# A change to a kernel

A Trainium2 kernel in Tile. Each change is traced through the code before it is run; then its result is given, and at the end why.

## The inputs

From the reference program:

~~~python
D_MODEL = 2048
BATCH = 1
SEQ = 512
DEPTH = 1
HEAD_DIM = 64
A_Q_HEADS = 12
A_KV_HEADS = 4
A_GROUP = A_Q_HEADS // A_KV_HEADS
WINDOW = 128
BLOCK = 128
B_HEADS = 12
C_HEADS = 4
C_HEAD_DIM = 128
MEM_TOKENS = 256
N_BRANCHES = 3
A_WIDTH = A_Q_HEADS * HEAD_DIM
A_KV_WIDTH = A_KV_HEADS * HEAD_DIM
B_WIDTH = B_HEADS * HEAD_DIM
C_WIDTH = C_HEADS * C_HEAD_DIM
EPS = 1e-6
NEG = -1e30
IN_SIZES = (A_WIDTH, A_KV_WIDTH, A_KV_WIDTH, A_WIDTH,
            B_WIDTH, B_WIDTH, B_WIDTH, B_WIDTH, B_HEADS,
            C_WIDTH, C_WIDTH,
            N_BRANCHES * D_MODEL)
IN_WIDTH = sum(IN_SIZES)
IN_OFFSETS = tuple(int(o) for o in np.cumsum(IN_SIZES)[:-1])
kernel_name = "hybrid_swa_fox_memory_gated_block"
_drawn_inputs = setup_inputs
def setup_inputs(seed: int = 0) -> dict:
    key = jax.random.key(seed)
    ks = jax.random.split(key, 20)
    f32 = jnp.float32
    nrm = lambda k, shape: jax.random.normal(k, shape, f32)
    return {
        "x": nrm(ks[0], (BATCH, SEQ, D_MODEL)),
        "mem": nrm(ks[1], (BATCH, MEM_TOKENS, D_MODEL)),
        "norm_gain": 1.0 + 0.02 * nrm(ks[2], (DEPTH, D_MODEL)),
        "mem_norm_gain": 1.0 + 0.02 * nrm(ks[3], (DEPTH, D_MODEL)),
        "w_in": nrm(ks[4], (DEPTH, D_MODEL, IN_WIDTH)) * D_MODEL ** -0.5,
        "b_forget": 3.0 + 0.5 * nrm(ks[5], (DEPTH, B_HEADS)),
        "q_gain_a": 1.0 + 0.02 * nrm(ks[6], (DEPTH, HEAD_DIM)),
        "k_gain_a": 1.0 + 0.02 * nrm(ks[7], (DEPTH, HEAD_DIM)),
        "sinks_a": 0.5 * nrm(ks[8], (DEPTH, A_Q_HEADS)),
        "q_gain_b": 1.0 + 0.02 * nrm(ks[9], (DEPTH, HEAD_DIM)),
        "k_gain_b": 1.0 + 0.02 * nrm(ks[10], (DEPTH, HEAD_DIM)),
        "q_gain_c": 1.0 + 0.02 * nrm(ks[11], (DEPTH, C_HEAD_DIM)),
        "k_gain_c": 1.0 + 0.02 * nrm(ks[12], (DEPTH, C_HEAD_DIM)),
        "w_mem_kv": nrm(ks[13], (DEPTH, D_MODEL, 2 * C_WIDTH)) * D_MODEL ** -0.5,
        "w_branch_a": nrm(ks[14], (DEPTH, A_WIDTH, D_MODEL)) * A_WIDTH ** -0.5,
        "w_branch_b": nrm(ks[15], (DEPTH, B_WIDTH, D_MODEL)) * B_WIDTH ** -0.5,
        "w_branch_c": nrm(ks[16], (DEPTH, C_WIDTH, D_MODEL)) * C_WIDTH ** -0.5,
        "w_out": nrm(ks[17], (DEPTH, D_MODEL, D_MODEL)) * D_MODEL ** -0.5,
    }
def setup_inputs(seed=0):
    import zlib
    import numpy as np
    out = dict(_drawn_inputs(seed))
    spreads = {}
    factors = {'norm_gain': 8.0,
     'mem_norm_gain': 8.0,
     'b_forget': 2.972,
     'q_gain_a': 8.0,
     'k_gain_a': 8.0,
     'sinks_a': 200.0,
     'q_gain_b': 8.0,
     'k_gain_b': 8.0,
     'q_gain_c': 8.0,
     'k_gain_c': 8.0}
    for name, (base, spread) in spreads.items():
        noise = np.random.default_rng([zlib.crc32(name.encode()), seed]).standard_normal(out[name].shape)
        drawn = base * np.exp(spread * noise) if base else spread * noise
        out[name] = __import__('jax').numpy.asarray(drawn.astype(out[name].dtype))
    for name, factor in factors.items():
        out[name] = (out[name] * factor).astype(out[name].dtype)
    return out
~~~

## The kernel

This version passes the check below.

~~~python
import heapq
import itertools
from contextlib import ExitStack
import numpy as np
import concourse.bass as bass
import concourse.tile as tile
from concourse import mybir
from concourse._compat import with_exitstack
from concourse.masks import make_identity
F32 = mybir.dt.float32
F32R = mybir.dt.float32r
AF = mybir.ActivationFunctionType
ALU = mybir.AluOpType
AX = mybir.AxisListType
PSUM = bass.MemoryType.PSUM
P = 128
D = 2048
S = 512
M = 256
KT = D // P
NT = S // P
EPS = 1e-6
NEG = -1e30
QA, KA, VA, ZA = 0, 768, 1024, 1280
QB, KB, VB, ZB, FB = 2048, 2816, 3584, 4352, 5120
QC, ZC, GATE = 5132, 5644, 6156
UK = 2
BOFF = (0, 512, 1024, 896)
BASES_B = (15, 24, 37, 47, 58, 71)
BASES_A = (12, 17.5, 23, 37.5, 43, 48.5, 54, 69, 74, 79, 84, 89)
BASES_C = (12, 22, 38, 48)
@with_exitstack
def tile_hybrid_block(ctx, tc, xT, x, memT, mem, ng, mng, w_in, b_forget, gqa, gka, sinks, gqb, gkb, gqc, gkc,
                      w_mem, w_a, w_b, w_c, w_out, relm, out):
    nc = tc.nc
    ve, ac, po, pe, sy = nc.vector, nc.scalar, nc.gpsimd, nc.tensor, nc.sync
    cp = ctx.enter_context(tc.tile_pool(name="cp", bufs=1))
    wp = ctx.enter_context(tc.tile_pool(name="wp", bufs=2))
    ps = ctx.enter_context(tc.tile_pool(name="ps", bufs=1, space=PSUM))
    def f32(ap):
        return ap.bitcast(F32)
    ident = cp.tile([P, P], F32, name="ident")
    make_identity(nc, ident)
    ngt = cp.tile([P, KT], F32, name="ngt")
    mngt = cp.tile([P, KT], F32, name="mngt")
    ac.dma_start(out=ngt, in_=ng)
    gains = {}
    mhalf = cp.tile([P, 32], F32, name="mhalf")
    po.memset(mhalf, -0.5)
    rstdb = cp.tile([P, S], F32, name="rstdb")
    warm = cp.tile([P, 32], F32, name="warm")
    ac.activation(warm, mhalf, AF.Exp)
    def late_constants():
        sy.dma_start(out=mngt, in_=mng)
        sy.dma_start(out=bfor, in_=b_forget.partition_broadcast(P))
        sy.dma_start(out=nsink, in_=sinks.partition_broadcast(P))
        later(20, lambda: po.tensor_scalar(nsink, nsink, -1.0, None, op0=ALU.mult))
        sy.dma_start(out=relt, in_=relm)
        for name, g, d in (("qa", gqa, 64), ("ka", gka, 64), ("qb", gqb, 64), ("kb", gkb, 64), ("qc", gqc, 128), ("kc", gkc, 128)):
            t = cp.tile([P, 1], F32, name=f"g_{name}")
            for o in range(0, P, d):
                sy.dma_start(out=t[o:o + d, :], in_=g)
            if name[0] == "q":
                t2 = cp.tile([P, 1], F32, name=f"gs_{name}")
                later(20, lambda t=t, t2=t2, d=d: ve.tensor_scalar(t2, t, float(np.float32(d) ** np.float32(-0.5)), None,
                                                                   op0=ALU.mult))
                t = t2
            gains[name] = t
    nsink = cp.tile([P, 12], F32, name="nsink")
    bfor = cp.tile([P, 12], F32, name="bfor")
    relt = cp.tile([P, 256], F32, name="relt")
    rstd = cp.tile([P, NT], F32, name="rstd")
    rstd2 = cp.tile([P, NT], F32, name="rstd2")
    mrstd = cp.tile([P, 2], F32, name="mrstd")
    cq = cp.tile([P, NT, 12], F32, name="cq")
    cdram = nc.dram_tensor("c_rows", (12, S), F32, kind="Internal").ap()
    ah = [cp.tile([P, UK, S], F32R, name=f"ah{i}", tag=f"ah{i}") for i in range(KT // UK)]
    al = [cp.tile([P, UK, S], F32R, name=f"al{i}", tag=f"al{i}") for i in range(KT // UK)]
    ys = {"B": cp.tile([P, 6, S], F32, name="ysB"), "A": cp.tile([P, 6, S], F32, name="ysA"),
          "C": cp.tile([P, 4, S], F32, name="ysC")}
    cnt = [0]
    agenda, seq = [], itertools.count()
    clock = [0.0]
    def at_slot(t, f):
        heapq.heappush(agenda, (t, next(seq), f))
    def later(dt, f):
        at_slot(clock[0] + dt, f)
    def tick():
        clock[0] += 0.5
        while agenda and agenda[0][0] <= clock[0]:
            heapq.heappop(agenda)[2]()
        for c in list(chains):
            c.advance()
    def flush():
        assert not chains
        while agenda:
            heapq.heappop(agenda)[2]()
    chains = []
    free = {"T": 2, "P": 2, "PT": 1, "Q": 3, "KH": 3, "KL": 2, "bias": 2, "cb": 2}
    def release(*names):
        for n in names:
            free[n] += 1
    class Chain:
        def __init__(self, base, steps):
            self.base = base
            self.steps = list(steps)
            chains.append(self)
        def advance(self):
            while self.steps and self.base + self.steps[0][0] <= clock[0]:
                o, takes, f = self.steps[0]
                if any(free[n] < takes.count(n) for n in takes):
                    self.base = clock[0] + 0.5 - o
                    return
                for n in takes:
                    free[n] -= 1
                self.steps.pop(0)
                f()
            if not self.steps:
                chains.remove(self)
    def weights(r0, segs, rows):
        cnt[0] += 1
        if not rows and cnt[0] % 2:
            raw = at.p.tile([P, 2, 512], F32, tag="cb", bufs=2, name=f"raw{cnt[0]}")
        else:
            raw = wp.tile([P, 2, 512], F32, tag="raw", name=f"raw{cnt[0]}")
        n = 0
        for w, c0, cn in segs:
            if rows:
                src = w[r0:r0 + 2 * P, c0:c0 + cn].rearrange("(k p) n -> p k n", p=P)
            else:
                src = w[r0:r0 + P, c0:c0 + 2 * cn].rearrange("p (k n) -> p k n", n=cn)
            sy.dma_start(out=raw[:, :, n:n + cn], in_=src)
            n += cn
        res = []
        for i in range(2):
            hi = wp.tile([P, 512], F32R, tag="whi", bufs=4, name=f"whi{cnt[0]}_{i}")
            lo = wp.tile([P, 512], F32R, tag="wlo", bufs=4, name=f"wlo{cnt[0]}_{i}")
            ac.copy(hi[:, :n], raw[:, i, :n])
            def low(i=i, hi=hi, lo=lo):
                ve.tensor_sub(lo[:, :n], raw[:, i, :n], f32(hi[:, :n]))
            if cnt[0] < 2:
                low()
            else:
                later(0.5 + 0.5 * i, low)
            res.append((hi, lo, n))
        return res
    def psum_pj(name):
        return ps.tile([P, 512], F32, tag="pj", bufs=4, name=name)
    class Stream:
        def __init__(self):
            self.units = []
            self.next_load = 0
            self.loaded = {}
        def add(self, name, segs, kind, act, nkt, evac, pre=None):
            banks = {}
            nu = nkt if kind == "mem" else nkt // UK
            for u in range(nu):
                self.units.append((name, segs, kind, act, evac, pre, u, nu, banks))
        def load(self, i):
            while self.next_load <= min(i, len(self.units) - 1):
                j = self.next_load
                name, segs, kind, act, evac, pre, u, nu, banks = self.units[j]
                if pre is not None and kind != "mem":
                    pre(u)
                if j == 0:
                    self.loaded[j] = first_unit(segs)
                elif kind == "mem":
                    self.loaded[j] = weights(u * P, segs, False)
                    pre(u)
                else:
                    self.loaded[j] = weights(u * UK * P, segs, True)
                self.next_load += 1
        def run(self, i):
            self.load(i + 1)
            name, segs, kind, act, evac, pre, u, nu, banks = self.units[i]
            ws = self.loaded.pop(i)
            xh, xl = act(u)
            last = u == nu - 1
            if kind == "mem":
                work = [(2 * c + t, c, 0, t) for c in range(2) for t in range(2)]
            elif last:
                work = [(b, k, k, b) for b in range(4) for k in range(UK)]
            else:
                work = [(b, k, k, b) for k in range(UK) for b in range(4)]
            todo = {}
            for b, w, k, t in work:
                todo[b] = todo.get(b, 0) + 3
                if u == 0 and b not in banks:
                    banks[b] = psum_pj(f"{name}_{b}")
            fresh = set(banks) if u == 0 else set()
            seqs = []
            for b, w, k, t in work:
                hi, lo, n = ws[w]
                c = slice(t * P, (t + 1) * P)
                if kind == "chan":
                    pb = banks[b]
                    ops = [(hi[:, c], xh[:, k, :]), (hi[:, c], xl[:, k, :]), (lo[:, c], xh[:, k, :])]
                else:
                    pb = banks[b][:, :n]
                    ops = [(xh[:, k, c], hi[:, :n]), (xh[:, k, c], lo[:, :n]), (xl[:, k, c], hi[:, :n])]
                seqs.append([(b, pb, a, m) for a, m in ops])
            if i == 0:
                seqs = [[q[o] for q in seqs[4 * k:4 * k + 4]] for k in range(UK) for o in range(3)]
            done = 0
            for ops in seqs:
                for b, pb, a, m in ops:
                    todo[b] -= 1
                    pe.matmul(pb, a, m, start=b in fresh, stop=last and not todo[b])
                    fresh.discard(b)
                    done += 1
                    if last and not todo[b]:
                        evac(b, banks[b])
                    if done % 3 == 0:
                        tick()
    st = Stream()
    def act_x(u):
        return ah[u], al[u]
    tok = tc.tile_pool(name="tok", bufs=1)
    tokp = tok.__enter__()
    early = tc.tile_pool(name="early", bufs=1)
    earlyp = early.__enter__()
    acc = earlyp.tile([P, UK, S], F32, name="acc")
    def x_part(u, t, k):
        g = ngt[:, u * UK + k:u * UK + k + 1]
        ac.activation(ah[u][:, k, :], t[:, k, :], AF.Copy, scale=g)
        return lambda: ve.scalar_tensor_tensor(out=al[u][:, k, :], in0=t[:, k, :], scalar=g, in1=f32(ah[u][:, k, :]),
                                               op0=ALU.mult, op1=ALU.subtract)
    def first_unit(segs):
        (w, c0, n), = segs
        raw = wp.tile([P, 2, 512], F32, tag="raw", name="raw0")
        t = earlyp.tile([P, UK, S], F32, tag="xraw", bufs=2, name="xraw0")
        res = []
        for k in range(UK):
            sy.dma_start(out=t[:, k, :], in_=xT[k * P:(k + 1) * P, :])
            sy.dma_start(out=raw[:, k, :n], in_=w[k * P:(k + 1) * P, c0:c0 + n])
        for k in range(UK):
            hi = wp.tile([P, 512], F32R, tag="whi", bufs=4, name=f"whi0_{k}")
            lo = wp.tile([P, 512], F32R, tag="wlo", bufs=4, name=f"wlo0_{k}")
            low = x_part(0, t, k)
            ve.tensor_copy(hi[:, :n], raw[:, k, :n])
            ve.tensor_sub(lo[:, :n], raw[:, k, :n], f32(hi[:, :n]))
            low()
            res.append((hi, lo, n))
        later(1, lambda: ac.activation(acc, t, AF.Square))
        return res
    def load_x(u):
        if u == 0:
            return
        t = earlyp.tile([P, UK, S], F32, tag="xraw", bufs=2, name=f"xraw{u}")
        sy.dma_start(out=t, in_=xT[u * UK * P:(u + 1) * UK * P, :].rearrange("(k p) n -> p k n", p=P))
        for k in range(UK):
            x_part(u, t, k)()
        sq = earlyp.tile([P, UK, S], F32, tag="xsq", bufs=2, name=f"xsq{u}")
        def square():
            ac.activation(sq, t, AF.Square)
            po.tensor_tensor(acc, acc, sq, op=ALU.add)
        later(1.5, square)
    def x_norm():
        ones = earlyp.tile([P, 2], F32, name="ones")
        po.memset(ones, 1.0)
        b = sbank("x_ss")
        ve.tensor_tensor(acc[:, 0, :], acc[:, 0, :], acc[:, 1, :], op=ALU.add)
        for t in range(NT):
            pe.matmul(b[:, 2 * t:2 * t + 2], acc[:, 0, t * P:(t + 1) * P], ones, start=(t == 0), stop=(t == NT - 1))
        v = earlyp.tile([P, NT], F32, name="v_x")
        ve.tensor_scalar(v, b[:, :2 * NT].rearrange("p (t c) -> p t c", c=2)[:, :, 0], 1.0 / D, EPS, op0=ALU.mult, op1=ALU.add)
        power(rstd, v, NT)
        later(2, lambda: ve.scalar_tensor_tensor(out=rstd2, in0=rstd, scalar=1.0 / 64, in1=rstd, op0=ALU.mult, op1=ALU.mult))
    def x_rows():
        bb = earlyp.tile([P, NT, P], F32, name="rstd_cols")
        ve.tensor_copy(bb, rstd.unsqueeze(2).to_broadcast([P, NT, P]))
        rb = sbank("rstd_rows")
        for t in range(NT):
            pe.matmul(rb[:, t * P:(t + 1) * P], bb[:, t, :], ident, start=(t == 0), stop=(t == NT - 1))
        ve.tensor_copy(rstdb, rb)
    def power(out_ap, v, n):
        po.tensor_tensor(out_ap, v, mhalf[:, :n], op=ALU.pow)
    def mem_norm(t0):
        ss = earlyp.tile([P, 2, 2], F32, name="ss_m")
        def load(t, c):
            r = earlyp.tile([P, 1024], F32, tag="xtok", bufs=2, name=f"xt{t}{c}")
            sy.dma_start(out=r, in_=mem[t * P:(t + 1) * P, c * 1024:(c + 1) * 1024])
            later(10, lambda: ac.activation(r, r, AF.Square, accum_out=ss[:, t, c:c + 1]))
        def finish():
            v = earlyp.tile([P, 2], F32, name="v_m")
            ve.tensor_tensor(v, ss[:, :, 0], ss[:, :, 1], op=ALU.add)
            ve.tensor_scalar(v, v, 1.0 / D, EPS, op0=ALU.mult, op1=ALU.add)
            power(mrstd, v, 2)
        for k in range(4):
            at_slot(t0 + 6 * k, lambda k=k: load(k // 2, k % 2))
        at_slot(t0 + 32, finish)
    def qk_tile(name, tag, n, bufs):
        return tokp.tile([P, NT, n], F32, tag=tag, bufs=bufs, name=name)
    def normalise(t, nh, hd, name, wait, bare=None):
        n = nh * hd
        r = tokp.tile([P, 3, 8], F32, tag="nr", bufs=4, name=f"nr_{name}")
        ss, v, rs = (r[:, i, :nh] for i in range(3))
        tv = t.rearrange("p (h d) -> p h d", d=hd)
        def square():
            j = tokp.tile([P, 512], F32, tag="sc", bufs=2, name=f"sq_{name}")
            ac.activation(j[:, :n], t, AF.Square)
            later(1, lambda: mean(j))
        def mean(j):
            ve.tensor_reduce(ss, j[:, :n].rearrange("p (h d) -> p h d", d=hd), axis=AX.X, op=ALU.add)
            ve.tensor_scalar(v, ss, 1.0 / hd if bare is None else rstd2[:, bare:bare + 1], EPS, op0=ALU.mult, op1=ALU.add)
            power(rs, v, nh)
        def scale():
            if bare is not None:
                ve.tensor_scalar(rs, rs, rstd[:, bare:bare + 1], None, op0=ALU.mult)
            ve.tensor_tensor(tv, tv, rs.unsqueeze(2).to_broadcast([P, nh, hd]), op=ALU.mult)
        later(wait, square)
        later(wait + 3, scale)
    toks = {}
    def evac_qk(key, tag, n, hd, bufs, scale=rstd, nt=NT, after=None, wait=0.5):
        nh = n // hd
        state = {}
        def f(b, pb, c0=0):
            if after is not None:
                after(b, pb)
            if b == 0:
                state["t"] = tokp.tile([P, nt, n], F32, tag=tag, bufs=bufs, name=f"t_{key}")
            t = state["t"]
            if scale is None:
                ac.copy(t[:, b, :], pb[:, c0:c0 + n])
            else:
                ac.activation(t[:, b, :], pb[:, c0:c0 + n], AF.Copy, scale=scale[:, b:b + 1])
            normalise(t[:, b, :], nh, hd, f"{key}{b}", wait, b if scale is None else None)
            if b == nt - 1:
                toks[key] = t
        return f
    def evac_v(key, nh):
        state = {}
        def f(b, pb, c0=0):
            if b == 0:
                state["v"] = tokp.tile([P, NT, nh, P], F32R, tag="V", bufs=1, name=f"V_{key}")
            v = state["v"]
            n = nh * 64
            src = pb[:, c0:c0 + n].rearrange("p (h d) -> p h d", d=64)
            ac.activation(v[:, b, :, 0:64], src, AF.Copy, scale=rstd[:, b:b + 1])
            ve.scalar_tensor_tensor(out=v[:, b, :, 64:128], in0=src, scalar=rstd[:, b:b + 1],
                                    in1=f32(v[:, b, :, 0:64]), op0=ALU.mult, op1=ALU.subtract)
            if b == NT - 1:
                toks[key] = v
        return f
    fl = cp.tile([P, NT, 12], F32, name="fl")
    def evac_f(b, pb):
        ve.scalar_tensor_tensor(out=fl[:, b, :], in0=pb[:, 384:396], scalar=rstd[:, b:b + 1], in1=bfor,
                                op0=ALU.mult, op1=ALU.add)
        if b == NT - 1:
            later(5, forget)
    def forget():
        def T(n):
            return earlyp.tile([P, NT * 12], F32, name=f"f_{n}")
        xv = fl.rearrange("p t h -> p (t h)")
        a, e, d, r, s, z, q, lf = (T(n) for n in "aedrszql")
        ops = [lambda: ve.scalar_tensor_tensor(out=a, in0=xv, scalar=-1.0, in1=xv, op0=ALU.mult, op1=ALU.max),
               lambda: ac.activation(e, a, AF.Exp, scale=-1.0),
               lambda: None,
               lambda: ve.tensor_scalar(d, e, 2.0, None, op0=ALU.add),
               lambda: ve.reciprocal(r, d),
               lambda: ve.tensor_mul(s, e, r),
               lambda: ve.tensor_mul(z, s, s),
               lambda: ve.tensor_scalar(q, z, 1.0 / 15, None, op0=ALU.mult)]
        for c in (13, 11, 9, 7, 5, 3):
            ops.append(lambda c=c: ve.scalar_tensor_tensor(out=q, in0=q, scalar=1.0 / c, in1=z, op0=ALU.add, op1=ALU.mult))
        ops += [lambda: ve.scalar_tensor_tensor(out=q, in0=q, scalar=1.0, in1=s, op0=ALU.add, op1=ALU.mult),
                lambda: ve.tensor_scalar(d, xv, 0.0, None, op0=ALU.min),
                lambda: ve.scalar_tensor_tensor(out=lf, in0=q, scalar=-2.0, in1=d, op0=ALU.mult, op1=ALU.add)]
        for n, f in enumerate(ops):
            later(0.5 * n, f)
        lfv = lf.rearrange("p (t h) -> p t h", h=12)
        later(11, lambda: forget_rows(lfv))
    def forget_rows(lfv):
        free["T"] -= 1
        later(1, lambda: release("T"))
        tp = tbank("f_tp")
        for t in range(NT):
            pe.transpose(tp[:12, t * P:(t + 1) * P], lfv[:, t, :], ident)
        rows = earlyp.tile([12, S], F32, name="f_rows")
        ve.tensor_copy(rows, tp[:12, :])
        zero = earlyp.tile([12, S], F32, name="f_zero")
        po.memset(zero, 0.0)
        cr = earlyp.tile([12, S], F32, name="f_cum")
        ve.tensor_tensor_scan(cr, rows, zero, 0.0, op0=ALU.add, op1=ALU.add)
        sy.dma_start(out=cdram, in_=cr)
        later(5, lambda: forget_cols(cr))
    def forget_cols(cr):
        free["T"] -= 1
        later(1, lambda: release("T"))
        tq = tbank("f_tq")
        for t in range(NT):
            pe.transpose(tq[:, t * 12:(t + 1) * 12], cr[:, t * P:(t + 1) * P], ident[:12, :12])
        ve.tensor_copy(cq.rearrange("p t h -> p (t h)"), tq[:, :48])
    class Attn:
        pass
    at = Attn()
    def tbank(name):
        return ps.tile([P, 512], F32, tag="T", bufs=2, name=name)
    def sbank(name):
        return ps.tile([P, 512], F32, tag="S", bufs=2, name=name)
    def avbank(name):
        return ps.tile([P, 512], F32, tag="T", bufs=2, name=name)
    def heads_T(t, col, nt, name):
        tb = tbank(name)
        for k in range(nt):
            pe.transpose(tb[:, k * P:(k + 1) * P], t[:, k, col:col + P], ident)
        return tb
    def q_stack(tb, half, g, name, n=S):
        q = at.p.tile([P, S], F32R, tag="Q", bufs=3, name=name)
        r = slice(half * 64, half * 64 + 64)
        ac.activation(q[0:64, :], tb[r, :], AF.Copy, scale=g[r, :])
        later(1, lambda: ve.scalar_tensor_tensor(out=q[64:128, :], in0=tb[r, :], scalar=g[r, :], in1=f32(q[0:64, :]),
                                                 op0=ALU.mult, op1=ALU.subtract))
        return q
    def k_stack(tb, half, g, name):
        kh = at.p.tile([P, S], F32R, tag="KH", bufs=3, name=name)
        kl = at.p.tile([64, S], F32R, tag="KL", bufs=2, name=name + "l")
        r = slice(half * 64, half * 64 + 64)
        ac.activation(kh[0:64, :], tb[r, :], AF.Copy, scale=g[r, :])
        later(1, lambda: ve.scalar_tensor_tensor(out=kl, in0=tb[r, :], scalar=g[r, :], in1=f32(kh[0:64, :]),
                                                 op0=ALU.mult, op1=ALU.subtract))
        ac.activation(kh[64:128, :], tb[r, :], AF.Copy, scale=g[r, :])
        return kh, kl
    def split(dst_hi, dst_lo, src):
        ac.copy(dst_hi, src)
        def low():
            ve.tensor_tensor(dst_lo, src, f32(dst_hi), op=ALU.subtract)
            release("T")
        later(0.5, low)
    def pv_out(av, dst, half, name):
        def copy():
            tmp = tokp.tile([P, 512], F32, tag="sc", bufs=2, name=name)
            ac.copy(tmp[0:64, :], av[64:128, :])
            later(1, lambda: add(tmp))
        def add(tmp):
            ve.tensor_tensor(dst, av[0:64, :], tmp[0:64, :], op=ALU.add)
            release("T")
        later(0.5, copy)
    def scores(dst, q, kh, kl, i, ks):
        qs = slice(i * P, (i + 1) * P)
        pe.matmul(dst, q[:, qs], kh[:, ks], start=True, stop=False)
        pe.matmul(dst, q[0:64, qs], kl[:, ks], start=False, stop=True)
    def scaled(p, den, i):
        ve.reciprocal(den[:, 4 + i:5 + i], den[:, i:i + 1])
        po.tensor_scalar(p, p, den[:, 4 + i:5 + i], None, op0=ALU.mult)
    def head_B(h, kv):
        s = {}
        def s1(i):
            q, kh, kl, v, hv, cb = kv()
            if i == 0:
                s["p"] = at.p.tile([P, 1288], F32, tag="P", bufs=2, name=f"pB{h}")
                s["den"] = at.p.tile([P, 8], F32, tag="den", bufs=2, name=f"denB{h}")
            p, den = s["p"], s["den"]
            o = (0, 128, 384, 768)[i]
            n = (i + 1) * P
            bi = s["b", i]
            sb = sbank(f"sB{h}_{i}")
            scores(sb[:, :n], q, kh, kl, i, slice(0, n))
            pi = p[:, o:o + n]
            nm = at.p.tile([P, 1], F32, tag="nm", bufs=4, name=f"nmB{h}_{i}")
            ve.tensor_tensor_reduce(out=pi, in0=sb[:, :n], in1=bi[:, :n], scale=-1.0, scalar=3.0e38,
                                    op0=ALU.add, op1=ALU.min, accum_out=nm)
            release("bias")
            later(0.5, lambda: ac.activation(pi, pi, AF.Exp, bias=nm, scale=-1.0, accum_out=den[:, i:i + 1]))
            later(2, lambda: scaled(pi, den, i))
        def sb(i):
            n = (i + 1) * P
            bi = at.p.tile([P, S], F32, tag="bias", bufs=2, name=f"biB{h}_{i}")
            po.tensor_scalar(bi[:, :n], kv()[5][:, :n], -1.0, cq[:, i, h:h + 1], op0=ALU.mult, op1=ALU.add)
            po.affine_select(out=bi[:, i * P:n], in_=bi[:, i * P:n], pattern=[[-1, P]], compare_op=ALU.is_ge,
                             fill=NEG, base=0, channel_multiplier=1)
            s["b", i] = bi
        def s2(g):
            p = s["p"]
            if g == 0:
                s["hi"] = at.p.tile([P, 1280], F32R, tag="PH", bufs=1, name=f"phB{h}")
                s["lo"] = at.p.tile([P, 1280], F32R, tag="PL", bufs=1, name=f"plB{h}")
            off = (0, 128, 384, 768)
            grp, o, n = (((0,), 0, 512), ((1, 3), 512, 512), ((2,), 1024, 256))[g]
            tb = tbank(f"ptB{h}_{grp[0]}")
            c = 0
            for j in grp:
                for i in range(j, NT):
                    pe.transpose(tb[:, c:c + P], p[:, off[i] + j * P:off[i] + (j + 1) * P], ident)
                    c += P
            split(s["hi"][:, o:o + n], s["lo"][:, o:o + n], tb[:, :n])
        def s3():
            q, kh, kl, v, hv, cb = kv()
            av = avbank(f"avB{h}")
            for j in range(NT):
                n = S - j * P
                for w, t in enumerate((s["hi"], s["lo"])):
                    pe.matmul(av[:, j * P:], v[:, j, hv, :], t[:, BOFF[j]:BOFF[j] + n],
                              start=(j == 0 and w == 0), stop=(j == NT - 1 and w == 1))
            pv_out(av, ys["B"][(h % 2) * 64:(h % 2) * 64 + 64, h // 2, :], h % 2, f"avsB{h}")
        def done():
            release("Q", "KH", "KL", *(["cb"] if h % 2 else []))
        steps = [(-4, ["bias"], lambda: sb(0)), (-2, ["bias"], lambda: sb(1)), (0, ["P"], lambda: s1(0)),
                 (1, [], lambda: s1(1)), (1.5, ["bias"], lambda: sb(2)), (2.5, ["bias"], lambda: sb(3)),
                 (3, [], lambda: s1(2)), (4, [], lambda: (s1(3), done())),
                 (11, ["T", "PT"], lambda: s2(0)), (12.5, ["T"], lambda: s2(1)),
                 (14, ["T"], lambda: (s2(2), release("P"))), (17, ["T"], lambda: (s3(), release("PT")))]
        return steps
    slopes = np.exp2((np.float32(-8.0) * np.arange(1, 13, dtype=np.float32) / np.float32(12)).astype(np.float32)).astype(np.float32)
    def head_A(h, kv):
        s = {}
        def s1(pr):
            q, kh, kl, v, hv = kv()
            if pr == 0:
                bi = s["bi"] = at.p.tile([P, S], F32, tag="bias", bufs=2, name=f"biA{h}")
                po.tensor_scalar(bi[:, :256], relt, -float(slopes[h]), None, op0=ALU.mult)
                p = at.p.tile([P, 1288], F32, tag="P", bufs=2, name=f"pA{h}")
                s["den"] = at.p.tile([P, 8], F32, tag="den", bufs=2, name=f"denA{h}")
                s["p"] = p[:, :1028].rearrange("p (i k) -> p i k", k=257)
                ve.tensor_copy(s["p"][:, :, 256:257], nsink[:, h:h + 1].unsqueeze(1).to_broadcast([P, NT, 1]))
            bi, den, pv = s["bi"], s["den"], s["p"]
            sb = sbank(f"sA{h}_{pr}").rearrange("p (i k) -> p i k", k=256)
            for i in (2 * pr, 2 * pr + 1):
                c = P if i == 0 else 0
                scores(sb[:, i % 2, c:], q, kh, kl, i, slice(i * P - P + c, i * P + P))
            for i in (2 * pr, 2 * pr + 1):
                c = P if i == 0 else 0
                nm = at.p.tile([P, 1], F32, tag="nm", bufs=4, name=f"nmA{h}_{i}")
                ve.tensor_tensor_reduce(out=pv[:, i, c:256], in0=sb[:, i % 2, c:], in1=bi[:, c:256], scale=-1.0,
                                        scalar=nsink[:, h:h + 1], op0=ALU.add, op1=ALU.min, accum_out=nm)
                later(0.5, lambda i=i, c=c, nm=nm: ac.activation(
                    pv[:, i, c:257], pv[:, i, c:257], AF.Exp, bias=nm, scale=-1.0, accum_out=den[:, i:i + 1]))
                later(2, lambda i=i, c=c: scaled(pv[:, i, c:256], den, i))
        def s2(g):
            pv = s["p"]
            if g == 0:
                s["hi"] = at.p.tile([P, 1280], F32R, tag="PH", bufs=1, name=f"phA{h}")
                s["lo"] = at.p.tile([P, 1280], F32R, tag="PL", bufs=1, name=f"plA{h}")
            tb = tbank(f"ptA{h}_{g}")
            c = 0
            for j in (2 * g, 2 * g + 1):
                pe.transpose(tb[:, c:c + P], pv[:, j, 128:256], ident)
                c += P
                if j < NT - 1:
                    pe.transpose(tb[:, c:c + P], pv[:, j + 1, 0:128], ident)
                    c += P
            o = g * 512
            split(s["hi"][:, o:o + c], s["lo"][:, o:o + c], tb[:, :c])
        def s3():
            q, kh, kl, v, hv = kv()
            av = avbank(f"avA{h}")
            for j in (0, 2, 1, 3):
                n = 256 if j < 3 else 128
                for w, t in enumerate((s["hi"], s["lo"])):
                    pe.matmul(av[:, j * P:j * P + n], v[:, j, hv, :], t[:, j * 256:j * 256 + n],
                              start=(j == 0 and w == 0), stop=(j == 3 and w == 1))
            pv_out(av, ys["A"][(h % 2) * 64:(h % 2) * 64 + 64, h // 2, :], h % 2, f"avsA{h}")
        def done():
            release("Q", "bias", *(["KH", "KL"] if h % 3 == 2 else []))
        return [(0, ["P", "bias"], lambda: s1(0)), (1, [], lambda: (s1(1), done())), (6.5, ["T", "PT"], lambda: s2(0)),
                (8, ["T"], lambda: (s2(1), release("P"))), (11, ["T"], lambda: (s3(), release("PT")))]
    def head_C(h, kv):
        s = {}
        def s1(pr):
            qh, ql, kh, kl, vh, vl = kv()
            if pr == 0:
                p = at.p.tile([P, 1288], F32, tag="P", bufs=2, name=f"pC{h}")
                s["den"] = at.p.tile([P, 8], F32, tag="den", bufs=2, name=f"denC{h}")
                s["p"] = p[:, :1024].rearrange("p (i k) -> p i k", k=M)
            pv, den = s["p"], s["den"]
            sb = sbank(f"sC{h}_{pr}").rearrange("p (i k) -> p i k", k=M)
            for i in (2 * pr, 2 * pr + 1):
                qs = slice(i * P, (i + 1) * P)
                dst = sb[:, i % 2, :]
                pe.matmul(dst, qh[:, qs], kh, start=True, stop=False)
                pe.matmul(dst, qh[:, qs], kl, start=False, stop=False)
                pe.matmul(dst, ql[:, qs], kh, start=False, stop=True)
            nm = at.p.tile([P, 2], F32, tag="nm2", bufs=2, name=f"nmC{h}_{pr}")
            ve.tensor_reduce(nm, sb, axis=AX.X, op=ALU.max, negate=True)
            for i in (2 * pr, 2 * pr + 1):
                later(0.5, lambda i=i: ac.activation(pv[:, i, :], sb[:, i % 2, :], AF.Exp, bias=nm[:, i % 2:i % 2 + 1],
                                                     scale=1.0, accum_out=den[:, i:i + 1]))
                later(2, lambda i=i: scaled(pv[:, i, :], den, i))
        def s2(j):
            pv = s["p"]
            if j == 0:
                s["hi"] = at.p.tile([P, 1280], F32R, tag="PH", bufs=1, name=f"phC{h}")
                s["lo"] = at.p.tile([P, 1280], F32R, tag="PL", bufs=1, name=f"plC{h}")
            tb = tbank(f"ptC{h}_{j}")
            for i in range(NT):
                pe.transpose(tb[:, i * P:(i + 1) * P], pv[:, i, j * P:(j + 1) * P], ident)
            split(s["hi"][:, j * S:(j + 1) * S], s["lo"][:, j * S:(j + 1) * S], tb)
        def s3():
            qh, ql, kh, kl, vh, vl = kv()
            av = avbank(f"avC{h}")
            c = slice(h * P, (h + 1) * P)
            n = 0
            for j in range(2):
                ph, pl = s["hi"][:, j * S:(j + 1) * S], s["lo"][:, j * S:(j + 1) * S]
                for a, m in ((vh[:, j, c], ph), (vh[:, j, c], pl), (vl[:, j, c], ph)):
                    pe.matmul(av, a, m, start=(n == 0), stop=(n == 5))
                    n += 1
            y = ys["C"][:, h, :]
            if ("C", h - h % 2) in ahead:
                later(1, lambda: ve.tensor_tensor(y, av, y, op=ALU.mult))
            else:
                later(1, lambda: ac.copy(y, av))
            later(1, lambda: release("T"))
        def done():
            release("Q", "Q", "KH", "KH")
        return [(0, ["P"], lambda: s1(0)), (1, [], lambda: (s1(1), done())), (6.5, ["T", "PT"], lambda: s2(0)),
                (8, ["T"], lambda: (s2(1), release("P"))), (11, ["T"], lambda: (s3(), release("PT")))]
    def plan(bases, heads):
        t0 = clock[0]
        for base, steps in zip(bases, heads, strict=True):
            Chain(t0 + base, steps)
    def heads_B(part):
        cache = {}
        def prep(pr, which):
            if which == "q":
                cb = at.p.tile([P, 2, S], F32, tag="cb", bufs=2, name=f"cb{part}{pr}")
                for e in range(2):
                    h = part * 6 + 2 * pr + e
                    sy.dma_start(out=cb[:, e, :], in_=cdram[h:h + 1, :].partition_broadcast(P))
                cache[pr, "c"] = cb
            src = toks[f"{which}B{part}"]
            tb = heads_T(src, pr * P, NT, f"t{which}B{part}{pr}")
            f, g = (q_stack, "qb") if which == "q" else (k_stack, "kb")
            cache[pr, which] = [f(tb, e, gains[g], f"{which}B{part}{pr}{e}") for e in range(2)]
            later(1, lambda: release("T"))
        def mk(hl):
            def kv():
                q, k = cache[hl // 2, "q"][hl % 2], cache[hl // 2, "k"][hl % 2]
                return q, k[0], k[1], toks[f"vB{part}"], hl, cache[hl // 2, "c"][:, hl % 2, :]
            pre = [(-11, ["T", "Q", "Q", "cb"], lambda: prep(hl // 2, "q")),
                   (-8, ["T", "KH", "KH", "KL", "KL"], lambda: prep(hl // 2, "k"))] if hl % 2 == 0 else []
            return pre + head_B(part * 6 + hl, kv)
        return [mk(hl) for hl in range(6)]
    def heads_A():
        qc_, kc_ = {}, {}
        def prep_q(h):
            part, pr = h // 6, (h % 6) // 2
            tq = heads_T(toks[f"qA{part}"], pr * P, NT, f"tqA{h}")
            qc_[h // 2] = [q_stack(tq, e, gains["qa"], f"qA{h}{e}") for e in range(2)]
            later(1, lambda: release("T"))
        def prep_k(g):
            tk = heads_T(toks["kA"], (g // 2) * P, NT, f"tkA{g}")
            kc_[g] = k_stack(tk, g % 2, gains["ka"], f"kA{g}")
            later(1, lambda: release("T"))
        def mk(h):
            def kv():
                g = h // 3
                return qc_[h // 2][h % 2], kc_[g][0], kc_[g][1], toks["vA"], g
            pre = [(-7, ["T", "Q", "Q"], lambda: prep_q(h))] if h % 2 == 0 else []
            pre += [(-5, ["T", "KH", "KL"], lambda: prep_k(h // 3))] if h % 3 == 0 else []
            return pre + head_A(h, kv)
        return [mk(h) for h in range(12)]
    def heads_C():
        cache = {}
        def prep_q(h):
            tq = heads_T(toks[f"qC{h // 2}"], (h % 2) * P, NT, f"tqC{h}")
            qh = at.p.tile([P, S], F32R, tag="Q", bufs=3, name=f"qhC{h}")
            ql = at.p.tile([P, S], F32R, tag="Q", bufs=3, name=f"qlC{h}")
            ac.activation(qh, tq, AF.Copy, scale=gains["qc"])
            later(1, lambda: ve.scalar_tensor_tensor(out=ql, in0=tq, scalar=gains["qc"], in1=f32(qh),
                                                     op0=ALU.mult, op1=ALU.subtract))
            cache["q", h] = (qh, ql)
            later(1, lambda: release("T"))
        def prep_k(h):
            tk = heads_T(toks["mk"], h * P, 2, f"tkC{h}")
            kh = at.p.tile([P, S], F32R, tag="KH", bufs=3, name=f"khC{h}")
            kl = at.p.tile([P, S], F32R, tag="KH", bufs=3, name=f"klC{h}")
            ac.activation(kh[:, :M], tk[:, :M], AF.Copy, scale=gains["kc"])
            later(1, lambda: ve.scalar_tensor_tensor(out=kl[:, :M], in0=tk[:, :M], scalar=gains["kc"],
                                                     in1=f32(kh[:, :M]), op0=ALU.mult, op1=ALU.subtract))
            cache["k", h] = (kh[:, :M], kl[:, :M])
            later(1, lambda: release("T"))
        def mk(h):
            def kv():
                return cache["q", h] + cache["k", h] + toks["mv"]
            return [(-7, ["T", "Q", "Q"], lambda: prep_q(h)), (-5, ["T", "KH", "KH"], lambda: prep_k(h))] + head_C(h, kv)
        return [mk(h) for h in range(4)]
    def two(f, g, split_at):
        def e(b, pb):
            f(b, pb, 0)
            g(b, pb, split_at)
        return e
    def b_chunks(part):
        c = part * 384
        st.add(f"qB{part}", [(w_in, QB + c, 384)], "tok", act_x, KT,
               evac_qk(f"qB{part}", "tq", 384, 64, 2, **({} if part else {"scale": None, "wait": 8})),
               None if part else load_x)
        segs = [(w_in, KB + c, 384)] + ([] if part else [(w_in, FB, 12)])
        st.add(f"kB{part}", segs, "tok", act_x, KT, evac_qk(f"kB{part}", "tk", 384, 64, 1, after=None if part else evac_f))
        st.add(f"vB{part}", [(w_in, VB + c, 384)], "tok", act_x, KT, evac_v(f"vB{part}", 6))
    b_chunks(0)
    n_p1 = len(st.units)
    b_chunks(1)
    n_p2 = len(st.units)
    for part in range(2):
        st.add(f"qA{part}", [(w_in, QA + part * 384, 384)], "tok", act_x, KT, evac_qk(f"qA{part}", "tq", 384, 64, 2))
    st.add("kvA", [(w_in, KA, 512)], "tok", act_x, KT, two(evac_qk("kA", "tk", 256, 64, 1), evac_v("vA", 4), 256))
    n_p3 = len(st.units)
    mact = {}
    def load_m(k0):
        if k0 == 0:
            mem_acts(0)
        if k0 % 2 == 1 and k0 + 1 < KT:
            mem_acts((k0 + 1) // 2)
    def mem_acts(u):
        t = tokp.tile([P, 512], F32, tag="sc", bufs=2, name=f"mraw{u}")
        tv = t.rearrange("p (k n) -> p k n", k=UK)
        sy.dma_start(out=tv, in_=memT[u * UK * P:(u + 1) * UK * P, :].rearrange("(k p) n -> p k n", p=P))
        h = at.p.tile([P, S], F32R, tag="KH", bufs=3, name=f"mh{u}").rearrange("p (k n) -> p k n", k=UK)
        l = at.p.tile([P, S], F32R, tag="Q", bufs=3, name=f"ml{u}").rearrange("p (k n) -> p k n", k=UK)
        mact[u] = (h, l)
        def part(k):
            g = mngt[:, u * UK + k:u * UK + k + 1]
            ac.activation(h[:, k, :], tv[:, k, :], AF.Copy, scale=g)
            later(0.5, lambda: ve.scalar_tensor_tensor(out=l[:, k, :], in0=tv[:, k, :], scalar=g, in1=f32(h[:, k, :]),
                                                       op0=ALU.mult, op1=ALU.subtract))
        for k in range(UK):
            if u == 0:
                part(k)
            else:
                later(1 + 0.5 * k, lambda k=k: part(k))
    ev_mk = evac_qk("mk", "tk", 512, 128, 1, scale=mrstd, nt=2, wait=3)
    mvs = {}
    def evac_m(b, pb):
        if b < 2:
            ev_mk(b, pb)
            return
        t = b - 2
        if t == 0:
            mvs["v"] = tokp.tile([P, 2, 2, 512], F32R, tag="V", bufs=1, name="V_C")
        v = mvs["v"]
        ac.activation(v[:, 0, t, :], pb, AF.Copy, scale=mrstd[:, t:t + 1])
        ve.scalar_tensor_tensor(out=v[:, 1, t, :], in0=pb, scalar=mrstd[:, t:t + 1], in1=f32(v[:, 0, t, :]),
                                op0=ALU.mult, op1=ALU.subtract)
        if t == 1:
            toks["mv"] = (v[:, 0], v[:, 1])
    ev_c = [evac_qk(f"qC{i}", "tq", 256, 128, 2) for i in range(2)]
    zorder = (("B", 0), ("B", 2), ("B", 4), ("C", 0), ("A", 0), ("A", 2), ("A", 4), ("C", 2))
    zcol = {"A": ZA, "B": ZB, "C": ZC}
    ahead = {("C", 0)}
    def evac_z(c):
        state, fin, mul = {}, [], []
        def f(b, pb):
            br, i = zorder[2 * c + b // 2]
            e = b % 2
            y = ys[br][:, i:i + 2, :]
            if e == 0:
                state[b] = at.p.tile([P, 2, S], F32, tag="cb", bufs=2, name=f"z{br}{i}")
            z = state[b - e]
            pre = (br, i) in ahead
            ve.tensor_tensor(y[:, e, :] if pre else z[:, e, :], pb, rstdb, op=ALU.mult)
            if e == 0:
                return
            if not pre:
                later(0.5, lambda: ve.tensor_tensor(y, y, z, op=ALU.mult))
            fin.append(lambda: ac.activation(z, y if pre else z, AF.Sigmoid))
            mul.append(lambda: ve.tensor_tensor(y, y, z, op=ALU.mult))
            if b == 3:
                later(1, lambda: [g() for g in fin])
                later(4, mul[0])
                later(5, mul[1])
        return f
    def add_z(c):
        segs = [(w_in, zcol[br] + i * P, 2 * P) for br, i in zorder[2 * c:2 * c + 2]]
        st.add(f"z{c}", segs, "chan", act_x, KT, evac_z(c))
    add_z(0)
    add_z(1)
    st.add("qC", [(w_in, QC, 512)], "tok", act_x, KT, two(ev_c[0], ev_c[1], 256))
    n_p4 = len(st.units)
    st.add("mem", [(w_mem, 0, 512)], "mem", lambda u: tuple(a[:, u % UK:u % UK + 1, :] for a in mact[u // UK]), KT,
           evac_m, load_m)
    n_pm = len(st.units)
    for c in range(2, 4):
        add_z(c)
    n_p5 = len(st.units)
    yacc = [None] * 4
    lp = {}
    ysplit = {}
    def evac_g(br, cg):
        state = {}
        def f(b, pb):
            if b == 0:
                state["g"] = lp["p"].tile([P, 4, S], F32, tag="g", bufs=1, name=f"g{br}{cg}")
                lp["g"] = state["g"]
            g = state["g"]
            ve.tensor_tensor(g[:, b, :], pb, rstdb, op=ALU.mult)
            if b % 2 == 1:
                later(0.5, lambda: ac.activation(g[:, b - 1:b + 1, :], g[:, b - 1:b + 1, :], AF.Sigmoid))
            if b == 3 and br == "C" and cg == 3:
                for i, dt in enumerate((1.5, 3, 9, 11, 13, 15)):
                    later(dt, lambda i=i: split_y(i))
        return f
    def evac_u(br, cg, first, last):
        def f(b, pb):
            if b == 0 and first:
                yacc[cg] = lp["p"].tile([P, 4, S], F32, name=f"yacc{cg}")
            g = lp["g"][:, b, :]
            y = yacc[cg][:, b, :]
            if first:
                ve.tensor_tensor(y, pb, g, op=ALU.mult)
                return
            tmp = lp["p"].tile([P, S], F32, tag="tmp", bufs=2, name=f"um{br}{cg}{b}")
            ve.tensor_tensor(tmp, pb, g, op=ALU.mult)
            po.tensor_tensor(y, y, tmp, op=ALU.add)
            if last and cg == 3 and b % 2 == 1:
                later(10 + b, lambda: split_y(6 + b // 2))
        return f
    def split_y(i):
        yh = cp.tile([P, UK, S], F32R, tag=f"ah{i}", name=f"yh{i}")
        yl = cp.tile([P, UK, S], F32R, tag=f"al{i}", name=f"yl{i}")
        src = yacc[i // 2][:, 2 * (i % 2):2 * (i % 2) + 2, :]
        ac.copy(yh, src)
        later(1, lambda: ve.tensor_tensor(yl, src, f32(yh), op=ALU.subtract))
        ysplit[i] = (yh, yl)
    def split_ys(br, u):
        h = lp["p"].tile([P, UK, S], F32R, tag=f"ysh{u}", bufs=1, name=f"ysh{br}{u}")
        l = lp["p"].tile([P, UK, S], F32R, tag=f"ysl{u}", bufs=1, name=f"ysl{br}{u}")
        src = ys[br][:, u * UK:(u + 1) * UK, :]
        ac.copy(h, src)
        later(1, lambda: ve.tensor_tensor(l, src, f32(h), op=ALU.subtract))
        ysplit[(br, u)] = (h, l)
    def act_ys(br):
        return lambda u: ysplit[(br, u)]
    def plan_ys(br, nk):
        def pre(u):
            if u in (2, 4, 6) and u // 2 - 1 < nk // UK:
                later(1, lambda: split_ys(br, u // 2 - 1))
        return pre
    br_w = {"A": (w_a, 6, 0), "B": (w_b, 6, 1), "C": (w_c, 4, 2)}
    order = ("B", "A", "C")
    for n, br in enumerate(order):
        w, nk, gi = br_w[br]
        for cg in range(4):
            st.add(f"g{br}{cg}", [(w_in, GATE + gi * D + cg * 512, 512)], "chan", act_x, KT, evac_g(br, cg),
               plan_ys(br, nk) if cg == 0 else None)
            st.add(f"u{br}{cg}", [(w, cg * 512, 512)], "chan", act_ys(br), nk, evac_u(br, cg, n == 0, n == 2))
    n_p6 = len(st.units)
    def evac_o(cg):
        def f(b, pb):
            r = xr[cg, b]
            ve.tensor_tensor(r, pb, r, op=ALU.add)
            sy.dma_start(out=out[b * P:(b + 1) * P, cg * 512:(cg + 1) * 512], in_=r)
        return f
    xr = {}
    def load_r(cg):
        def f(u):
            if u != 0:
                return
            for b in range(4):
                xr[cg, b] = lp["p"].tile([P, 512], F32, tag="xr", bufs=4, name=f"xr{cg}{b}")
                po.dma_start(out=xr[cg, b], in_=x[b * P:(b + 1) * P, cg * 512:(cg + 1) * 512])
        return f
    for cg in range(4):
        st.add(f"o{cg}", [(w_out, cg * 512, 512)], "tok", lambda u: ysplit[u], KT, evac_o(cg), load_r(cg))
    def run(lo, hi):
        for k in range(lo, hi):
            st.run(k)
    manual = tc.manual_schedule(engines={mybir.EngineType.PE, mybir.EngineType.DVE, mybir.EngineType.Activation, mybir.EngineType.Pool})
    manual.__enter__()
    wz = earlyp.tile([P, S], F32R, name="wz")
    ve.memset(rstdb, 0.0)
    ve.tensor_copy(wz, rstdb)
    wb = tbank("warm_up")
    for _ in range(9):
        pe.matmul(wb, wz[:, :P], wz, start=True, stop=True)
    st.load(1)
    at_slot(20, late_constants)
    at_slot(34, x_norm)
    run(0, 8)
    mem_norm(clock[0] + 4)
    later(12, x_rows)
    run(8, n_p1)
    early.__exit__(None, None, None)
    atp = tc.tile_pool(name="at", bufs=1)
    at.p = atp.__enter__()
    plan(BASES_B, heads_B(0))
    run(n_p1, n_p2)
    plan(BASES_B, heads_B(1))
    run(n_p2, n_p3)
    plan(BASES_A, heads_A())
    run(n_p3, n_pm)
    plan(BASES_C, heads_C())
    run(n_pm, n_p5)
    flush()
    atp.__exit__(None, None, None)
    tok.__exit__(None, None, None)
    with tc.tile_pool(name="late", bufs=1) as latep:
        lp["p"] = latep
        run(n_p5, len(st.units))
        flush()
        manual.__exit__(None, None, None)
_NAMES = ["xT", "x", "memT", "mem", "ng", "mng", "w_in", "b_forget", "gqa", "gka", "sinks", "gqb", "gkb", "gqc", "gkc",
          "w_mem", "w_a", "w_b", "w_c", "w_out", "relm"]
def kernel(**inputs):
    import concourse.bacc as bacc
    from concourse.bass_utils import run_bass_kernel_spmd
    def layer(n):
        return np.asarray(inputs[n])[0]
    xi, mi = layer("x"), layer("mem")
    rel = np.arange(P)[:, None] + P - np.arange(2 * P)[None, :]
    relm = np.where((rel >= 0) & (rel < P), rel, 1e33).astype(np.float32)
    vals = {
        "xT": xi.T, "x": xi, "memT": mi.T, "mem": mi,
        "ng": layer("norm_gain").reshape(KT, P).T, "mng": layer("mem_norm_gain").reshape(KT, P).T,
        "w_in": layer("w_in"), "b_forget": layer("b_forget").reshape(1, 12), "sinks": layer("sinks_a").reshape(1, 12),
        "gqa": layer("q_gain_a").reshape(64, 1), "gka": layer("k_gain_a").reshape(64, 1),
        "gqb": layer("q_gain_b").reshape(64, 1), "gkb": layer("k_gain_b").reshape(64, 1),
        "gqc": layer("q_gain_c").reshape(128, 1), "gkc": layer("k_gain_c").reshape(128, 1),
        "w_mem": layer("w_mem_kv"), "w_a": layer("w_branch_a"), "w_b": layer("w_branch_b"), "w_c": layer("w_branch_c"),
        "w_out": layer("w_out"), "relm": relm,
    }
    nc = bacc.Bacc("TRN2", target_bir_lowering=False, num_devices=1)
    arrays, args = {}, {}
    for n in _NAMES:
        a = np.ascontiguousarray(vals[n])
        arrays[f"in_{n}_dram"] = a
        args[n] = nc.dram_tensor(f"in_{n}_dram", a.shape, mybir.dt.from_np(a.dtype), kind="ExternalInput").ap()
    out = nc.dram_tensor("out_0_dram", (S, D), F32, kind="ExternalOutput").ap()
    with tile.TileContext(nc) as tc:
        tile_hybrid_block(tc, *[args[n] for n in _NAMES], out)
    r = run_bass_kernel_spmd(nc, [arrays], core_ids=[0])
    return r.results[0]["out_0_dram"].reshape(1, S, D)
~~~

## The check

Each version is built for the chip and then run in the instruction-level simulator with its race detector on. The run must end, and the outputs must be finite and agree with the reference within bounds. A version can fail by a data race, a semaphore race, a deadlock, NaN or inf, wrong values, a read of memory that it has not written, or a refusal by the build. The simulator fills memory that was never written with NaN and refuses most reads of bytes that still belong to an earlier tile. Tile gives a tile its slot at its first write; tiles of one tag take their slots in the order in which the code first writes them, while other ready work may be reordered; a deadlock over slots is found when the kernel is built.

## Change 1, to the kernel above

~~~diff
--- before.py
+++ after.py
@@ -26,7 +26,7 @@
 QC, ZC, GATE = 5132, 5644, 6156
 UK = 2
 BOFF = (0, 512, 1024, 896)
-BASES_B = (15, 24, 37, 47, 58, 71)
+BASES_B = ((15, 24, 37, 47, 58, 71), (15, 24, 37, 47, 58, 71))
 BASES_A = (12, 17.5, 23, 37.5, 43, 48.5, 54, 69, 74, 79, 84, 89)
 BASES_C = (12, 22, 38, 48)
 @with_exitstack
@@ -228,7 +228,7 @@
     def first_unit(segs):
         (w, c0, n), = segs
         raw = wp.tile([P, 2, 512], F32, tag="raw", name="raw0")
-        t = earlyp.tile([P, UK, S], F32, tag="xraw", bufs=2, name="xraw0")
+        t = earlyp.tile([P, UK, S], F32, tag="xraw", bufs=3, name="xraw0")
         res = []
         for k in range(UK):
             sy.dma_start(out=t[:, k, :], in_=xT[k * P:(k + 1) * P, :])
@@ -246,7 +246,7 @@
     def load_x(u):
         if u == 0:
             return
-        t = earlyp.tile([P, UK, S], F32, tag="xraw", bufs=2, name=f"xraw{u}")
+        t = earlyp.tile([P, UK, S], F32, tag="xraw", bufs=3, name=f"xraw{u}")
         sy.dma_start(out=t, in_=xT[u * UK * P:(u + 1) * UK * P, :].rearrange("(k p) n -> p k n", p=P))
         for k in range(UK):
             x_part(u, t, k)()
@@ -838,8 +838,11 @@
     def evac_o(cg):
         def f(b, pb):
             r = xr[cg, b]
-            ve.tensor_tensor(r, pb, r, op=ALU.add)
-            sy.dma_start(out=out[b * P:(b + 1) * P, cg * 512:(cg + 1) * 512], in_=r)
+            w = 256 if cg == 3 and b == 3 else 512
+            for o in range(0, 512, w):
+                c = slice(o, o + w)
+                ve.tensor_tensor(r[:, c], pb[:, c], r[:, c], op=ALU.add)
+                (ac if o else sy).dma_start(out=out[b * P:(b + 1) * P, cg * 512 + o:cg * 512 + o + w], in_=r[:, c])
         return f
     xr = {}
     def load_r(cg):
@@ -865,17 +868,17 @@
         pe.matmul(wb, wz[:, :P], wz, start=True, stop=True)
     st.load(1)
     at_slot(20, late_constants)
-    at_slot(34, x_norm)
+    at_slot(36.5, x_norm)
     run(0, 8)
     mem_norm(clock[0] + 4)
-    later(12, x_rows)
+    later(20, x_rows)
     run(8, n_p1)
     early.__exit__(None, None, None)
     atp = tc.tile_pool(name="at", bufs=1)
     at.p = atp.__enter__()
-    plan(BASES_B, heads_B(0))
+    plan(BASES_B[0], heads_B(0))
     run(n_p1, n_p2)
-    plan(BASES_B, heads_B(1))
+    plan(BASES_B[1], heads_B(1))
     run(n_p2, n_p3)
     plan(BASES_A, heads_A())
     run(n_p3, n_pm)
~~~

### Trace

1. Hunks in order.
   - `BASES_B` becomes a pair of identical tuples.
   - Tag `xraw` goes from 2 to 3 slots, in `first_unit` and in `load_x`.
   - `evac_o` splits the last tile (cg 3, b 3) into two 256-column halves. The second store goes out on the `ac` queue.
   - `x_norm` moves from slot 34 to 36.5. It touches `acc`, PSUM tag `S`, `v_x`, `rstd` and `rstd2`.
   - `x_rows` moves from `later(12, ...)` to `later(20, ...)`. It touches `rstd_cols`, tag `S` and `rstdb`.
   - The two `plan` calls index `BASES_B[0]` and `BASES_B[1]`.

2. `BASES_B`. Does any other use still expect a flat tuple? The only uses are the two `plan` lines, and both are indexed. Each tuple has 6 entries and `heads_B` returns 6 lists, so `zip(..., strict=True)` is content. The numbers are unchanged, so this hunk has no effect on the program.

3. `xraw` at 3 slots. One tile is UK·S·4 = 2·512·4 = 4096 bytes per partition, so growth is 4096 bytes while `early` is open. The sum then:
   - cp: `ah` and `al` 16·4096 = 65536; `ys` 16·2048 = 32768; `ident` 512, `rstdb` 2048, `relt` 1024, and about 1000 of small tiles. About 102,900.
   - wp: `raw` 8192, `whi` 8192, `wlo` 8192. Total 24,576.
   - tok: `tq` 2·6144, `tk` 6144, `V` 12288, `nr` 384, `sc` 4096. Total 35,200.
   - early: `acc` 4096, `xraw` 12288, `xsq` 8192, `xtok` 8192, `rstd_cols` 2048, eight forget tiles 1536, three row tiles 6144, small tiles. About 42,500. `wz` adds 2048, making about 44,600.

   The total is about 207,300 bytes. The Trainium skill's SBUF page gives about 208 KiB usable, which is 212,992 bytes. About 5.7 KB remains, and padding of the roughly two dozen tiny tiles takes under 1 KB of that. It fits. Slot reuse only loosens: `xraw3` now reuses the slot of `xraw0` instead of `xraw1`.

4. `evac_o`. For cg 3, b 3, w = 256 and o = 0, 256. The columns are `r[:, 0:256]` and `r[:, 256:512]`, and the DRAM columns are 1536+0 and 1536+256, each 256 wide. The halves are disjoint, together cover 512, and each store reads only the half written just before it. PSUM `pb` is the sole PSUM input, SBUF `r` the other, which is legal for VectorE. `ac` has issued a DMA before (`ac.dma_start(out=ngt, in_=ng)`). For all other tiles w = 512 gives one trip and the old instruction pair.

5. `x_norm` at 36.5. The clock needs exact values. A "tok" unit issues 4 banks · 2 k · 3 = 24 matmuls, and `if done % 3 == 0: tick()` adds 0.5 eight times, so 4.0 per unit. Unit 0 is only regrouped, still 24. The x squares: `later(1.5, square)` is set when unit u is loaded. `run(6)` loads unit 7 at clock 24, so the last accumulation into `acc` is traced at 25.5, well before 36.5. `acc` is complete when `x_norm` reads it.

6. Who reads what `x_norm` produces? It writes `rstd` at once through `power(rstd, v, NT)`, but `rstd2` through `later(2, lambda: ve.scalar_tensor_tensor(out=rstd2, ...))`, so at 36.5 + 2 = 38.5. The readers of `rstd2` are in `normalise.mean`: `rstd2[:, bare:bare + 1]` when `bare` is not None. That is qB0, added with `"scale": None, "wait": 8`, where `bare` is `b`.

7. When does `mean` for b = 0 run? Unit 7 of qB0 starts at clock 28 with `last` true, and its work order is b outer, k inner. Bank 0 finishes on matmul 6. The tick after matmul 3 has moved the clock to 28.5, and `evac(b, banks[b])` comes before the tick of matmul 6. So the evacuation is at 28.5. `later(wait, square)` lands at 36.5 and `square` does `later(1, lambda: mean(j))`, at 37.5. The write of `rstd2` is at 38.5. The first mean therefore precedes the write by 1.0, that is two ticks.

8. Could heap order rescue it? Entries sort by (t, seq). At 36.5 `x_norm` pops before `square` since its seq is older, but its deferred write still carries t = 38.5. At 37.5 the mean of b = 0 pops with nothing earlier pending for `rstd2`. With the former slot, the write fell at 36 and the mean at 37.5, so the order held. For b = 1 the evacuation is at 29.5, the mean at 38.5; its seq, given at 37.5, is later than the write's, given at 36.5, so it comes after. Only `rstd2[:, 0:1]` for bank 0 is read early.

9. Is `rstd2` written anywhere else first? It is `cp.tile([P, NT], F32, name="rstd2")` and its only write is that lambda; no memset covers it. The DVE order is fixed by `tc.manual_schedule` over DVE and the code order, and both read and write are on `ve`. No dependency can put the later-traced write before the read; Tile sees a write after a read. The tile has no first write, hence no slot, when it is read. The bytes are unwritten: the read is refused, or yields NaN into `v`, the power, and `qB0`.

10. `rstd` itself: `scale` of b = 0 runs at 28.5 + 11 = 39.5, after the write at 36.5. That closes.

11. `x_rows`: clock is 32 after `run(0, 8)`, so it runs at 52, before `early` closes at 96. It takes an `S` bank while no scores exist, and `rstdb` is first read by the z chunks, long after. `mem_norm` is unchanged, finishing at 68.

12. Weighing. The one fault is the read of `rstd2` by the first `mean`, certain since the trace order is fixed. It is met early and before any numeric comparison. The forecast is a read of never-written memory; NaN as the reported form is the nearest alternative, a refusal by the build the next.

Verdict before the run: it reads memory that it has not written, or goes out of bounds (chance of passing: 3 in 100).

### Result

The version read memory that it had not written, or went out of bounds.

~~~text
RuntimeError: Attempt to read data for sbuf tensor rstd2_81 (id: 16) accessed memory that's uninitialized
~~~

## Trying a fix

Steps 7 to 9 found this: `rstd2` in the message is the tile whose sole write is traced at 38.5, after the first `mean` at 37.5. The repair must put the reads later; raising `wait` does so and keeps `x_norm` at 36.5.

~~~diff
--- before.py
+++ after.py
@@ -684,5 +684,5 @@
         c = part * 384
         st.add(f"qB{part}", [(w_in, QB + c, 384)], "tok", act_x, KT,
-               evac_qk(f"qB{part}", "tq", 384, 64, 2, **({} if part else {"scale": None, "wait": 8})),
+               evac_qk(f"qB{part}", "tq", 384, 64, 2, **({} if part else {"scale": None, "wait": 10})),
                None if part else load_x)
         segs = [(w_in, KB + c, 384)] + ([] if part else [(w_in, FB, 12)])
~~~

With `wait` 10 the first `square` falls at 38.5 and its `mean` at 39.5, one slot after the write at 38.5. The four scales end at 44.5, before kB0 needs `nr` slots near 60 and before `heads_B` reads `qB0` past 96. No tile grows. The remaining risk is a second fault in the split store or the moved `x_rows`, hidden so far; both look sound in the code. Chance of passing: 93 in 100.

The patched version passed the check.

The pass confirms that two more slots of `wait` put all four reads of `rstd2` after its write, in an order that the code fixes; the patched version was not run on a chip. That is a cure. It gives up no hunk, only moves the squares, means and scales of qB0 two slots later. Shortening the `later(2, ...)` in `x_norm` to 1 would also serve: the write would tie with `mean` at 37.5 and win by sequence. So the words "must put the reads later" above were too strict: an earlier write does it as well. No hunk was tested alone.

## Why change 1 failed

The deciding rule comes from the code: the agenda sorts by slot, then by sequence, and `tc.manual_schedule` keeps the order of `ve` as the code traces it. A read traced before the only write cannot be made to wait for it. Before the change a lead of 1.5 slots, and nothing else, protected the read. A chip would be harmed (not run): the failing version gives the first 128 tokens of qB0 a norm from whatever bytes the slot holds.

The trace in hindsight. Steps 6 to 8 decided it, and their slots recount.

Step 11 has false words: "`rstdb` is first read by the z chunks, long after"; it is first read by `ve.tensor_copy(wz, rstdb)` in the warm-up. The z chunks are the first readers of what `x_rows` writes, so its conclusion stands.

Step 9's "hence no slot" applies the check's rule on first writes to a read with no write before it; the simulator reported only that the tile's bytes were uninitialised. Step 12's doubt between an unwritten read, NaN and a build refusal is settled: the simulator refused the read. Both builds went through, so the space total of step 3 did fit. The patched version keeps the split store, the third `xraw` slot and the later `x_rows`, and passes with them.

To carry over. When a change moves a step on a hand-written agenda, recompute the slot of every write it makes, at once or deferred with `later`, and compare it with the slot of each reader, and with its sequence where the slots tie, the earliest bank first.
